# A change to a kernel

A Trainium2 kernel in raw Bass. Each change is traced through the code before it is run; then its result is given, and at the end why.

## The inputs

From the reference program:

~~~python
D_MODEL = 1024
BATCH = 1
SEQ = 512
DEPTH = 1
DEC_BATCH = 8
DEC_SEQ = 1
PAST_LEN = 4096
PAGE_SIZE = 128
D_CONV = D_MODEL // 2
D_RWKV = D_MODEL - D_CONV
D_MIX = D_CONV + D_RWKV
CONV_W = 31
HEAD_DIM = 64
N_HEADS = D_RWKV // HEAD_DIM
LORA_W = 64
LORA_A = 64
LORA_G = 160
D_SHIFT = 3 * D_RWKV + LORA_W + LORA_A + LORA_G
D_IN = 2 * D_CONV + D_SHIFT
V_COL = 2 * D_CONV + 2 * D_RWKV
GN_EPS = 64e-5
LN_EPS = 1e-5
N_EXPERTS = 64
D_EXPERT = 256
TOP_K = 8
N_GROUPS = 8
TOPK_GROUPS = 4
ROUTED_SCALE = 2.5
MOE_BLOCK = 128
ALPHA = (2.0 * DEPTH) ** 0.25
BETA = (8.0 * DEPTH) ** -0.25
kernel_name = "hymba_conformer_rwkv7_moe_deepnorm_step"
~~~

The reference program's inputs, by name, type and shape:

~~~text
x_prompt: float32 [1, 512, 1024]
x_sample: float32 [8, 1, 1024]
state_conv: float32 [1, 8, 30, 512]
state_shift: float32 [1, 8, 1824]
state_wkv: float32 [1, 8, 8, 64, 64]
w_in: float32 [1, 1024, 2848]
mu_shift: float32 [1, 1824]
conv_w: float32 [1, 31, 512]
conv_b: float32 [1, 512]
conv_ln_g: float32 [1, 512]
conv_ln_b: float32 [1, 512]
w0: float32 [1, 512]
w_up: float32 [1, 64, 512]
a0: float32 [1, 512]
a_up: float32 [1, 64, 512]
g_up: float32 [1, 160, 512]
k_k: float32 [1, 512]
k_a: float32 [1, 512]
r_k: float32 [1, 8, 64]
gn_g: float32 [1, 512]
gn_b: float32 [1, 512]
w_out: float32 [1, 1024, 1024]
ln1_g: float32 [1, 1024]
ln1_b: float32 [1, 1024]
router_w: float32 [1, 1024, 64]
router_bias: float32 [1, 64]
exp_gate: float32 [1, 64, 1024, 256]
exp_up: float32 [1, 64, 1024, 256]
exp_down: float32 [1, 64, 256, 1024]
sh_gate: float32 [1, 1024, 256]
sh_up: float32 [1, 1024, 256]
sh_down: float32 [1, 256, 1024]
ln2_g: float32 [1, 1024]
ln2_b: float32 [1, 1024]
~~~

## The kernel

This version passes the check below. Parts that the changes do not touch are left out, as marked.

~~~python
from contextlib import ExitStack
import concourse.bass as bass
from concourse import mybir
F32 = mybir.dt.float32
U32 = mybir.dt.uint32
BF16 = mybir.dt.bfloat16
ALU = mybir.AluOpType
ACT = mybir.ActivationFunctionType
AX = mybir.AxisListType.X
P = 128
D = 1024
KD = D // P
T = 512
B = 8
TT = T + B
HALF = TT // 2
TM = T // P
DC = 512
CT = DC // P
CW = 31
H = 8
N = 64
# ... lines 23 to 29 left out
E = 64
FE = 256
# ... lines 32 to 35 left out
NB = 4
SLOTS = 6
STEPS = 2 * NB
FIRST = 2
EXPERT_FLOATS = 3 * KD * FE
ALPHA = 2.0 ** 0.25
# ... lines 42 to 45 left out
TOK_TILES = [(i * P, P) for i in range(TM)] + [(T, B)]
NT = len(TOK_TILES)
# ... lines 48 to 56 left out
ZB = 2
# ... lines 58 to 67 left out
        self.eng, self.sem, self.state = eng, sem, state
# ... lines 69 to 73 left out
    t0, n = TOK_TILES[i]
    return slice(t0, t0 + n)
def place(m, at, *shape):
    size = 1
    for n in shape:
        size *= n
    assert at + size <= SLOTS * EXPERT_FLOATS
    names = "abcde"[:len(shape)]
    flat = m.w_exp[:, at:at + size]
    return flat.rearrange(f"p ({' '.join(names)}) -> p {' '.join(names)}", **dict(zip(names, shape)))
def view(t, at, *shape):
    size = 1
    for n in shape:
        size *= n
    names = "abcde"[:len(shape)]
    return t[:, at:at + size].rearrange(f"p ({' '.join(names)}) -> p {' '.join(names)}", **dict(zip(names, shape)))
# ... lines 90 to 95 left out
class Taps:
    def __init__(self, nc, m, ch):
        self.nc, self.m, self.ch = nc, m, ch
    def take(self, count):
        m = self.m
        for _ in range(count):
            i, j = m.taps_done // CW, m.taps_done % CW
            out, u = m.conv[:, i, 0:T], m.u_pad[:, i, j:j + T]
            w = m.params[:, i, j:j + 1]
            if j == 0:
                b = m.params[:, i, par("conv_b"):par("conv_b") + 1]
                self.ch.link(self.nc.vector.tensor_scalar(out, u, w, b, ALU.mult, ALU.add))
# ... lines 108 to 113 stand in the diff
        def ps(name, shape, dt=F32):
            return ctx.enter_context(nc.psum_tensor(name, shape, dt))
        def sem(name):
            m.spent.append(ctx_out.enter_context(nc.semaphore(name)))
            return m.spent[-1]
# ... lines 119 to 130 left out
        e_after = view(m.arena, m.AT_X1 + ZB * (1 + TT) + TT, T)
        cum = view(m.arena, m.AT_X1 + ZB * (1 + TT) + TT + T, T)
        a_dec = view(m.x_area, 0, CT, T)
        b_grown = view(m.x_area, CT * T, CT, T)
        k_grown = m.o_t[:].rearrange("p i t -> p (i t)")[:, 0:CT * T].rearrange("p (i t) -> p i t", i=CT)
        flat = m.inside[:].rearrange("p j h a t -> p (j h a t)")
# ... lines 137 to 143 stand in the diff
        sol_t = place(m, m.AT_KR + L * L, L, L)
        prod = place(m, m.AT_KR + 2 * L * L, L * L)
# ... lines 146 to 177 left out
        r_ready = sem("r_ready")
# ... lines 179 to 186 stand in the diff
        pairs_done = sem("pairs_done")
# ... lines 188 to 206 left out
        with nc.Block() as block:
            @block.sync
            def _(sp):
# ... lines 210 to 227 left out
                sp.wait_ge(sample_kept, 2 * CT)
# ... lines 229 to 252 stand in the diff
                for g in range(XT_GROUPS):
# ... lines 254 to 261 left out
                    if g == 0:
                        act.dma_start(par_rows[0:CW, :], m.conv_w).then_inc(small_loaded, 16)
                        for name in PARAMS:
                            act.dma_start(par_rows[par(name):par(name) + 1, :], m.vec[name]).then_inc(small_loaded, 16)
# ... lines 266 to 301 left out
                def square(i):
                    act.wait_ge(shifted, 2 * at_shift["k", i] + 2)
                    nc.scalar.activation(k_square, m.zs("k", i), ACT.Square,
                                         scale=m.params[:, i, par("k_k"):par("k_k") + 1]).then_inc(squared, 1)
# ... lines 306 to 381 left out
            def _(pe):
# ... lines 383 to 416 left out
                def col(c, halfway=None):
                    w = column(*COLS[c])[1]
                    pe.wait_ge(m.w_loaded[c % WB], 16 * (c // WB + 1))
                    if c >= 2:
                        pe.wait_ge(m.tile_taken, c - 1)
                    for k in range(KD):
                        if k == KD // 2 and halfway is not None:
                            halfway()
                        for b in range(2):
                            last = nc.tensor.matmul(banks(pz[0:w, c % 2, :])[:, b, :], m.w_col[:, c % WB, k, 0:w],
                                                    halves(m.x_t[:, k, :])[:, b, :], start=(k == 0), stop=(k == KD - 1))
                    last.then_inc(m.tile_projected, 1)
# ... lines 429 to 487 left out
                def read_inside(g):
                    j, odd = g // 2, g % 2
                    free(("in", g))
                    b = in_bank[g]
                    r = slice(N * odd, N * odd + N)
                    for i in range(CT):
                        for part in range(3):
                            for c in range(CM):
                                t = slice(j * P + L * c, j * P + L * (c + 1))
                                q = slice(L * c, L * (c + 1))
                                keys = (k_grown, k_grown, b_grown)[part]
                                reads = (a_dec, m.r_dec, m.r_dec)[part]
                                last = nc.tensor.matmul(pin[q, b, i, part, :], keys[r, i, t], reads[r, i, t], start=True, stop=True)
                    last.then_inc(inside_done, 1)
# ... lines 502 to 529 left out
                cv, u = at_col["v", 0], 3 * CT
# ... lines 531 to 538 left out
                read_inside(1)
                col(cv + 4, lambda: (turn_rows(u + 6), turn_rows(u + 7)))
                read_inside(2)
                read_inside(3)
# ... lines 543 to 554 stand in the diff
                ch = Chain(dve, m.vector_step, m.vector_count)
                taps = Taps(nc, m, ch)
# ... lines 557 to 582 left out
                def glu(i):
                    dve.wait_ge(m.tile_taken, at_col["glu_gate", i] + 1)
                    u = m.u_pad[:, i, CW - 1:CW - 1 + TT]
                    nc.vector.tensor_tensor(u, u, m.glu_sig[:], ALU.mult).then_inc(glu_used, 1)
                    dve.wait_ge(glu_used, i + 1)
# ... lines 588 to 626 left out
                def mask_inside(g):
                    j, odd = g // 2, g % 2
                    dve.wait_ge(inside_done, g + 1)
                    nc.vector.tensor_tensor(m.inside[:, j, odd::2], pin[:, in_bank[g]], mask[:].unsqueeze(1).broadcast_to([P, CT, 3, L]),
                                            ALU.mult).then_inc(inside_taken, 1)
# ... lines 632 to 655 left out
                for odd in range(2):
                    dve.wait_ge(pairs_done, odd + 1)
                    nc.vector.tensor_tensor(lower[:, odd::2, :], pairs[:, odd].rearrange("p j i t -> p (j i) t"),
                                            m.below[:].unsqueeze(1).broadcast_to([P, TM * CT, L]), ALU.mult).then_inc(pairs_taken, 1)
# ... lines 660 to 665 left out
                for t in range(1, L):
# ... lines 667 to 669 left out
                    ch.link(nc.vector.tensor_tensor(pr, sol_t[:, 0:t, 0:t], sys_n[:, t, 0:t].unsqueeze(1).broadcast_to([P, t, t]), ALU.mult))
                    last = nc.vector.tensor_reduce(sol_t[:, 0:t, t], pr, AX, ALU.add)
                    if t < L - 1:
# ... lines 673 to 686 stand in the diff
                constants(nc, m, consts_ready, all_consts)(pool)
                copy = nc.gpsimd.tensor_copy
                for i in range(CT):
# ... lines 690 to 692 left out
                    copy(m.sample_vec[:, 3, i, :], m.zs("k", i)[:, T:TT]).then_inc(sample_kept, 1)
                    pool.wait_ge(shifted, 2 * at_shift["r", i] + 2)
                    copy(m.sample_vec[:, 4, i, :], m.zs("r", i)[:, T:TT]).then_inc(sample_kept, 1)
# ... lines 696 to 699 left out
                for i in range(CT):
                    pool.wait_ge(shifted, 2 * at_shift["v", i] + 2)
                    copy(m.sample_vec[:, 5, i, :], m.zs("v", i)[:, T:TT]).then_inc(sample_kept, 1)
# ... lines 703 to 708 left out
        self.before = (q + 1) // 2
# ... lines 710 to 714 left out
def lists(nc, m, ctx_out):
    def sb(name, shape, dt=F32):
        return ctx_out.enter_context(nc.sbuf_tensor(name, shape, dt))
    def sem(name):
        return ctx_out.enter_context(nc.semaphore(name))
    m.x_area = sb("x_area", [P, KD * TT])
# ... lines 721 to 749 left out
        last = nc.tensor.matmul(pl[0:CAP, s % 2, 0:6], m.member[:, s % 2, i, :],
                                m.table[:, bass.ds(q, 1), i, :].rearrange("p o c -> p (o c)"),
                                start=(i == 0), stop=(i == NT - 1))
# ... lines 753 to 767 left out
def gather(nc, m, pool, job):
    q, s = job.q, job.s
    pool.wait_ge(m.rows_ready, 2 * q + 2)
    if job.has_before(NB):
        pool.wait_ge(m.x_turned, 2 * (q - NB + 1))
    pool.sem_inc(m.waits_over)
    nc.gpsimd.indirect_dma_start(m.x_list[:, s, :], None, m.scr_x1,
                                 bass.IndirectOffsetOnAxis(ap=m.row[:, job.l:job.l + 1], axis=0),
# ... lines 776 to 784 stand in the diff
    sp.dma_start(m.expert_down[s].rearrange("p j d -> p (j d)"), one_expert(m.exp_down, q)).then_inc(m.down_loaded[s], 16)
def recur_and_mix(nc, m, ctx_out):
    SLICE = 16
# ... lines 788 to 802 stand in the diff
    GONE = -3e38
    QD = D // 4
    with ExitStack() as ctx:
        def ps(name, shape, dt=F32):
            return ctx.enter_context(nc.psum_tensor(name, shape, dt))
        def sem(name):
            return ctx_out.enter_context(nc.semaphore(name))
# ... lines 810 to 813 left out
        st = place(m, m.UPPER, 32, N)
# ... lines 815 to 822 left out
        gate = view(m.arena, m.AT_X1 + DC, DC)
# ... lines 824 to 828 left out
        g_up1 = view(m.arena, m.AT_BUSY + 2 * DC, DC)[0:32]
        stat = view(m.arena, m.AT_BUSY + 3 * DC, 3, 4, H)
        s_a = view(m.arena, m.AT_BUSY + 3 * DC + 12 * H, 32)
# ... lines 832 to 838 stand in the diff
        ph = ps("ph", [P, 2, 1024])
# ... lines 840 to 844 left out
        py = pt
# ... lines 846 to 849 left out
        p_out = py[:, :, 0:DC // 2].rearrange("p two (i c) -> p two i c", i=CT)
        p_read = py[:, :, DC // 2:DC].rearrange("p b (i d t) -> p b i d t", i=CT, d=2)
        p_sum = ph[:, 1, :]
        w_out = m.w_out_half
# ... lines 854 to 861 stand in the diff
# ... lines 862 to 864 left out
            assert free[0] <= m.AT_X1
# ... lines 866 to 871 left out
        before = while_inverse_is_over(P)
# ... lines 873 to 881 left out
        scores, sel, top, eq, hit = (view(m.arena, 3 * TT + n * NT * E, NT * E) for n in range(5))
        scores, sel, hit = (ap.rearrange("p (i e) -> p i e", i=NT) for ap in (scores, sel, hit))
        top = top.rearrange("p (n k) -> p n k", k=8)
# ... lines 885 to 887 left out
# ... lines 888 to 908 stand in the diff
        read_done = sem("read_done")
        read_taken = sem("read_taken")
        move_done = sem("move_done")
# ... lines 912 to 914 left out
        y_done = sem("y_done")
        row_done = sem("row_done")
        row_taken = sem("row_taken")
# ... lines 918 to 932 left out
        conv_scaled = sem("conv_scaled")
# ... lines 934 to 948 left out
        x1_stored = sem("x1_stored")
# ... lines 950 to 953 left out
        m.first_sems.close()
# ... lines 955 to 961 left out
# ... lines 962 to 968 stand in the diff
        ROWS = [("col", 0), ("col", 1)]
        for n in range(NCH):
            ROWS += [("col", COLUMN[n])] if n in COLUMN else []
# ... lines 972 to 975 left out
        use = {r: n for n, r in enumerate(ROWS)}
        def rows(h):
            return slice(N * (h % 2), N * (h % 2) + N)
        def tile(pos):
            t0, n = TOK_TILES[ORDER[pos]]
# ... lines 981 to 992 left out
        def quarter(ap, c):
            return ap[32 * c:32 * c + B, 0:QD]
# ... lines 995 to 1000 stand in the diff
                sp.dma_start(gn_g[:], m.vec["gn_g"].broadcast_to([P, DC])).then_inc(gn_loaded, 16)
                sp.dma_start(gn_b[:], m.vec["gn_b"].broadcast_to([P, DC])).then_inc(gn_loaded, 16)
                for t in range(5):
                    sp.wait_ge(row_taken, use["tail", t] + 1)
# ... lines 1005 to 1011 left out
                sp.wait_ge(row_taken, use["col", 2 * LATE - 1] + 1)
                for c in range(2):
                    sp.dma_start(m.w_out_half[c][:], m.w_out[:, c * 512:(c + 1) * 512].rearrange("(k p) n -> p k n", p=P)).then_inc(m.w_out_loaded[c], 16)
                sp.wait_ge(sample_y_ready, 1)
                sp.dma_start(m.scr_y.rearrange("b (h two v) -> (b h two) v", two=2, v=32), s_y[:]).then_inc(sample_y_stored, 16)
                sp.wait_ge(sample_y_stored, 16)
                sp.dma_start(sample_y, m.scr_y).then_inc(sample_y_loaded, 16)
# ... lines 1019 to 1066 stand in the diff
                sp.wait_ge(tails_stored[0], 16 * 6)
                sp.wait_ge(tails_stored[1], 16 * 4)
            @block.gpsimd
            def _(pool):
                for spent in m.spent:
                    pool.sem_clear(spent)
# ... lines 1073 to 1093 left out
            def _(pe):
# ... lines 1095 to 1208 left out
                def turn_out(i):
                    pos = ORDER.index(i)
                    n = TOK_TILES[i][1]
                    row_free("out", i)
                    pe.wait_ge(o_ready, pos + 1)
                    for k in range(CT):
                        last = nc.tensor.transpose(pz[:, k * P:k * P + n], o_of(pos)[0:n, k * P:(k + 1) * P], m.ident[0:n, 0:n])
                    last.then_inc(row_done, 1)
# ... lines 1217 to 1288 left out
                for n in range(NCH):
# ... lines 1290 to 1309 left out
                    if n in TURN:
                        turn_out(ORDER[TURN[n]])
                    if n == CONV:
                        pe.wait_ge(conv_done, 1)
# ... lines 1314 to 1326 stand in the diff
                row_free("final", 0)
                pe.wait_ge(state_ready, NCH + 1)
                for h in range(H):
                    half = pz[0:N, h // 2 * N:(h // 2 + 1) * N] if h % 2 == 0 else pst[0:N, h // 2, :]
                    last = nc.tensor.transpose(half, state[rows(h), NCH % RING, h // 2, :], m.ident[rows(h), rows(h)])
                last.then_inc(row_done, 1)
# ... lines 1333 to 1392 left out
            def _(act):
# ... lines 1394 to 1430 left out
                def copy_out(i):
                    t0, n = TOK_TILES[i]
                    row("out", i)
                    nc.scalar.copy(m.o_t[:, :, t0:t0 + n],
                                   pz[:].rearrange("p (k t) -> p k t", k=CT)[:, :, 0:n]).then_inc(row_taken, 1)
                def square(pos):
                    i, t0, n = tile(pos)
                    act.wait_ge(centred, pos + 1)
                    if pos >= 1:
                        act.wait_ge(summed, pos)
                    nc.scalar.activation(y_sq[0:n, :], y_of(pos)[0:n, :], ACT.Square).then_inc(gn_squared, 1)
                def scale_bonus(pos):
                    i, t0, n = tile(pos)
                    if 2 <= i < TM:
                        act.wait_ge(row_done, use["out", i - 2] + 1)
                    if i == TM:
                        act.wait_ge(tails_stored[1], 16 * 4)
                    for h in range(H):
                        hc = slice(h * N, (h + 1) * N)
                        last = nc.scalar.activation(o_of(pos)[0:n, hc], m.v_rows[0:n, i, hc], ACT.Copy, scale=m.bonus[0:n, i, h:h + 1])
                    last.then_inc(bonus_scaled, 1)
# ... lines 1452 to 1478 left out
                for n in range(NCH):
# ... lines 1480 to 1504 left out
                    if n in TURN:
# ... lines 1506 to 1520 stand in the diff
                    act.wait_ge(conv_scaled, i + 1)
# ... lines 1522 to 1527 left out
                nc.scalar.copy(state_rows[:, 1::2, :], pst[0:N]).then_inc(row_taken, 1)
# ... lines 1529 to 1540 left out
                for i, (t0, n) in enumerate(TOK_TILES):
# ... lines 1542 to 1550 left out
                    for half in range(2):
                        act.wait_ge(x1_turned, 2 * i + half + 1)
                        nc.scalar.copy(x1_t[:, 4 * half:4 * half + 4, t0:t0 + n],
                                       pt[:, half, :].rearrange("p (k t) -> p k t", k=4)[:, :, 0:n]).then_inc(x1_t_ready, 1)
# ... lines 1555 to 1558 left out
                act.wait_ge(sample_state_ready, 2)
                for j in range(2):
# ... lines 1561 to 1563 left out
                    nc.scalar.activation(halves(sh_sig[:]), banks(ph[:, 1, :]), ACT.Sigmoid)
                    nc.scalar.copy(halves(sh_gate[:]), banks(ph[:, 1, :])).then_inc(sh_sig_ready, 1)
                    act.wait_ge(sh_done, 2 * j + 2)
                    nc.scalar.copy(halves(sh_h[:, j, :]), banks(ph[:, 0, :])).then_inc(sh_up_ready, 1)
# ... lines 1568 to 1580 stand in the diff
            def _(dve):
                ch = Chain(dve, m.vector_step, m.vector_count)
                taps = Taps(nc, m, ch)
                tt = nc.vector.tensor_tensor
                by_parity = lambda ap: ap.rearrange("p (i two c) -> p two i c", two=2, c=N)
                def centre(pos):
                    i, t0, n = tile(pos)
                    yv = by_parity(y_of(pos)[0:n, :])
                    mean = stat[0:n, slot(pos), 0, :].rearrange("p (two i) -> p two i", two=2)
                    if i < TM:
                        dve.wait_ge(y_done, i + 1)
                        src = p_out
                    else:
                        dve.wait_ge(sample_y_loaded, 16)
                        src = yv
                    ch.link(nc.vector.tensor_reduce(mean, src, AX, ALU.add))
                    ch.link(nc.vector.tensor_scalar(stat[0:n, slot(pos), 0, :], stat[0:n, slot(pos), 0, :], 1.0 / N, None, ALU.mult))
                    tt(yv, src, mean.unsqueeze(3).broadcast_to([n, 2, CT, N]), ALU.subtract).then_inc(centred, 1)
                def squares(pos):
                    n = tile(pos)[2]
                    dve.wait_ge(gn_squared, pos + 1)
                    nc.vector.tensor_reduce(stat[0:n, slot(pos), 1, :].rearrange("p (two i) -> p two i", two=2), by_parity(y_sq[0:n, :]), AX, ALU.add).then_inc(summed, 1)
# ... lines 1603 to 1606 left out
                def finish_out(pos):
                    i, t0, n = tile(pos)
                    yi, oi = y_of(pos)[0:n, :], o_of(pos)[0:n, :]
                    if pos == 0:
                        dve.wait_ge(gn_loaded, 32)
                    dve.wait_ge(normed, pos + 1)
                    ch.link(tt(yi, yi, gn_g[0:n, :], ALU.mult))
                    ch.link(tt(yi, yi, gn_b[0:n, :], ALU.add))
                    dve.wait_ge(bonus_scaled, pos + 1)
                    ch.link(tt(oi, oi, yi, ALU.add))
                    dve.wait_ge(row_taken, use["gate", i] + 1)
                    tt(oi, oi, gate[0:n, :], ALU.mult).then_inc(o_ready, 1)
# ... lines 1619 to 1649 left out
                def sample_state(part):
                    vs = slice(part * SLICE, (part + 1) * SLICE)
                    values = lambda ap: ap[:, vs].unsqueeze(2).broadcast_to([P, SLICE, N])
                    s = st[:, vs, :]
                    tt(s, s, keys(sv[:, 0, :]), ALU.mult)
                    ch.link(tt(outer_late, values(sval), keys(sv[:, 3, :]), ALU.mult))
                    ch.link(tt(s, s, outer_late, ALU.add))
                    ch.link(tt(outer_late, values(s_a), keys(sv[:, 2, :]), ALU.mult))
                    tt(s, s, outer_late, ALU.add).then_inc(sample_state_ready, 1)
                    dve.wait_ge(sample_state_ready, part + 1)
# ... lines 1660 to 1663 left out
                for n in range(NCH):
# ... lines 1665 to 1690 left out
                    if n == TAPS_OVER:
# ... lines 1692 to 1698 stand in the diff
                        last.then_inc(conv_centred, 1)
                    if n in SUM:
                        squares(SUM[n])
                    dve.wait_ge(step_done, n + 1)
                    tt(new, new, pst[:], ALU.add).then_inc(state_ready, 1)
                def layer_norm(i, n):
# ... lines 1705 to 1710 left out
                    for c in range(2):
                        cs = slice(c * 512, (c + 1) * 512)
# ... lines 1713 to 1723 left out
                    ch.link(nc.vector.reciprocal(aggr[0:n, 3:4], aggr[0:n, 2:3]))
# ... lines 1725 to 1736 stand in the diff
                    dve.wait_ge(conv_gated, i + 1)
                    tt(m.conv[:, i, :], m.conv[:, i, :], sq[:, i, :], ALU.mult).then_inc(conv_ready, 1)
                squares(4)
# ... lines 1740 to 1747 left out
                dve.wait_ge(ln_loaded, 32)
# ... lines 1749 to 1757 stand in the diff
                sel_g = sel[:].rearrange("p i (g e) -> p (i g) e", g=G)
                for g in range(NT * G):
                    last = nc.vector.max(top[:, g, :], sel_g[:, g, :])
# ... lines 1761 to 1793 left out
                for part in range(3):
                    col = m.table[:, :, :, 3 + part]
# ... lines 1796 to 1812 left out
                def residual(i):
# ... lines 1814 to 1827 stand in the diff
                    if i < FIRST:
                        read_list(nc, m, dve, Job(i), pt)
                        build_member(nc, m, dve, Job(FIRST + i))
def experts(nc, m, ctx_out):
    x_list, weight, row = m.x_list, m.weight, m.row
    gathered, added, x_turned, weight_ready, waits_over = m.gathered, m.added, m.x_turned, m.weight_ready, m.waits_over
    with ExitStack() as ctx:
        def sb(name, shape, dt=F32):
            return ctx.enter_context(nc.sbuf_tensor(name, shape, dt))
        def ps(name, shape, dt=F32):
            return ctx.enter_context(nc.psum_tensor(name, shape, dt))
        def sem(name):
            return ctx_out.enter_context(nc.semaphore(name))
# ... lines 1841 to 1853 left out
        y_done = sem("y_list_done")
# ... lines 1855 to 1916 left out
        def weigh_act(act, job):
            q, s = job.q, job.s
            act.wait_ge(y_done, 2 * q + 1)
# ... lines 1920 to 1923 left out
        def weigh_dve(dve, job):
            q, s = job.q, job.s
            dve.wait_ge(y_done, 2 * q + 2)
# ... lines 1927 to 1930 left out
        def add_rows(pool, job):
# ... lines 1932 to 1937 left out
            nc.gpsimd.indirect_dma_start(m.scr_f, bass.IndirectOffsetOnAxis(ap=row[:, job.l:job.l + 1], axis=0), y_list[:, s % 2, :], None,
                                         bounds_check=TT - 1, oob_is_err=False, compute_op=ALU.add).then_inc(added[s % 2], 16)
# ... lines 1940 to 1955 stand in the diff
# ... lines 1956 to 1967 left out
            def _(dve):
# ... lines 1969 to 1983 left out
# ... lines 1984 to 1989 stand in the diff
# ... lines 1990 to 1998 left out
            def _(act):
# ... lines 2000 to 2005 stand in the diff
                    if q + 2 < E:
                        copy_turned(act, Job(q + 2))
# ... lines 2008 to 2015 stand in the diff
# ... lines 2016 to 2018 left out
def overflow(nc, m, ctx_out):
    with ExitStack() as ctx:
        def sb(name, shape, dt=F32):
            return ctx.enter_context(nc.sbuf_tensor(name, shape, dt))
        def ps(name, shape, dt=F32):
            return ctx.enter_context(nc.psum_tensor(name, shape, dt))
        def sem(name):
            return ctx_out.enter_context(nc.semaphore(name))
        w_gu = (m.expert_gate[0], m.expert_up[0])
        w_down = m.expert_down[0]
        place = sb("place", [P, NT])
# ... lines 2030 to 2055 left out
        y_done = sem("o_y_done")
# ... lines 2057 to 2156 left out
def finish(nc, m, ctx_out):
    with ExitStack() as ctx:
        def sb(name, shape, dt=F32):
            return ctx.enter_context(nc.sbuf_tensor(name, shape, dt))
        def sem(name):
            return ctx_out.enter_context(nc.semaphore(name))
# ... lines 2163 to 2263 left out
def kernel_program(nc, a, outs):
# ... lines 2265 to 2274 left out
    m.vec = {n: a[n] if n != "r_k" else a[n].rearrange("l h n -> l (h n)")
             for n in PARAMS + ["gn_g", "gn_b", "ln1_g", "ln1_b", "ln2_g", "ln2_b", "router_bias"]}
# ... lines 2277 to 2289 left out
    m.new_wkv_s = outs[7].rearrange("l b h (two v) k -> (l b h two) (v k)", two=2)
    m.scr_lower = nc.dram_tensor("scr_lower", (P, L * L), F32).ap()
    m.scr_solved = nc.dram_tensor("scr_solved", (P, L * L), F32).ap()
    m.scr_sample = nc.dram_tensor("scr_sample", (6, B, DC), F32).ap()
    m.scr_y = nc.dram_tensor("scr_y", (B, DC), F32).ap()
    m.scr_x1 = nc.dram_tensor("scr_x1", (TT + CAP, D), F32).ap()
    m.scr_f = nc.dram_tensor("scr_f", (TT + CAP, D), F32).ap()
    m.MAX_JOBS = -(-TT // CAP)
    m.EXTRA = TT * K // CAP
    with ExitStack() as top:
        def sb(name, shape, dt=F32):
            return top.enter_context(nc.sbuf_tensor(name, shape, dt))
        m.vector_step = top.enter_context(nc.semaphore("vector_step"))
        m.vector_count = [0]
        m.pool_step = top.enter_context(nc.semaphore("pool_step"))
# ... lines 2305 to 2310 stand in the diff
        m.eps_gn = sb("eps_gn", [P, 1])
# ... lines 2312 to 2327 left out
        m.expert_up = [place(m, at(s, 1), KD, FE) for s in range(SLOTS)]
        m.expert_down = [place(m, at(s, 2), 2, D) for s in range(SLOTS)]
        m.UPPER = 2 * EXPERT_FLOATS
        m.AT_ROWS = KD * TT
# ... lines 2332 to 2338 stand in the diff
        m.down_loaded = [top.enter_context(nc.semaphore(f"down_loaded{i}")) for i in range(SLOTS)]
        m.w_out_loaded = [top.enter_context(nc.semaphore(f"w_out_loaded{i}")) for i in range(2)]
        m.x_again_loaded = [top.enter_context(nc.semaphore(f"x_again_loaded{i}")) for i in range(2)]
        m.w_loaded = [top.enter_context(nc.semaphore(f"w_loaded{i}")) for i in range(WB)]
        m.tile_projected = top.enter_context(nc.semaphore("tile_projected"))
# ... lines 2344 to 2349 stand in the diff
            size = 1
# ... lines 2351 to 2362 left out
        with ExitStack() as mid:
# ... lines 2364 to 2368 left out
            m.arena = mid.enter_context(nc.sbuf_tensor("arena", [P, m.AT_X1 + NT * D], F32))
# ... lines 2370 to 2400 left out
            m.zs = lambda kind, i: place(m, homes[kind, i], TT)
            prepare(nc, m, m.first_sems)
            recur_and_mix(nc, m, top)
        m.ln2_g = sb("ln2_g", [P, D])
# ... lines 2405 to 2410 stand in the diff
        "conv_ln_g", "conv_ln_b", "w0", "w_up", "a0", "a_up", "g_up", "k_k", "k_a", "r_k", "gn_g", "gn_b", "w_out",
        "ln1_g", "ln1_b", "router_w", "router_bias", "exp_gate", "exp_up", "exp_down", "sh_gate", "sh_up", "sh_down",
        "ln2_g", "ln2_b"]
_OUTS = [(1, T, D), (B, 1, D), (1, 1, CW - 1, DC), (1, 1, DS), (1, 1, H, N, N), (1, B, CW - 1, DC), (1, B, DS),
# ... lines 2415 to 2431 left out
~~~

## The check

Each version is built for the chip and then run in the instruction-level simulator with its race detector on. The run must end, and the outputs must be finite and agree with the reference within bounds. A version can fail by a data race, a semaphore race, a deadlock, NaN or inf, wrong values, a read of memory that it has not written, or a refusal by the build. The simulator fills memory that was never written with NaN and refuses most reads of bytes that still belong to an earlier tile.

## Change 1, to the kernel above

~~~diff
--- before.py
+++ after.py
@@ -108,6 +108,9 @@
             else:
                 self.ch.link(self.nc.vector.scalar_tensor_tensor(out, u, w, out, ALU.mult, ALU.add))
             m.taps_done += 1
+def store_sample(sp, m, s):
+    sp.wait_ge(m.sample_copied, s + 1)
+    sp.dma_start(m.scr_sample[s], m.sample_rows[s % 2]).then_inc(m.sample_stored[s % 2], 16)
 def prepare(nc, m, ctx_out):
     SETS = TM * H
     with ExitStack() as ctx:
@@ -137,7 +140,7 @@
         kk, kb = flat[:, 0:TT], flat[:, TT:2 * TT]
         e_inverse, b_end = flat[:, 2 * TT:2 * TT + T], flat[:, 2 * TT + T:2 * TT + 2 * T]
         lower = place(m, m.AT_KR + (2 * CT + 1) * TT, SETS, L)
-        sample_rows = (cum[0:B, :], e_after[0:B, :])
+        m.sample_rows = (cum[0:B, :], e_after[0:B, :])
         k_square = lower.rearrange("p s t -> p (s t)")[:, 0:TT]
         mask = place(m, m.AT_KR + (2 * CT + 1) * TT + SETS * L, 3, L)
         sys_n = place(m, m.AT_KR, L, L)
@@ -179,8 +182,8 @@
         bonus_in = sem("bonus_in")
         bonus_done = sem("bonus_done")
         sample_turned = sem("sample_turned")
-        sample_copied = sem("sample_copied")
-        sample_stored = [sem(f"sample_stored{b}") for b in range(2)]
+        sample_rows = m.sample_rows
+        sample_copied, sample_stored = m.sample_copied, m.sample_stored
         bonus_taken = sem("bonus_taken")
         turned = sem("turned")
         turned_taken = sem("turned_taken")
@@ -229,24 +232,14 @@
                 sp.dma_start(sys_n.rearrange("p t j -> p (t j)"), m.scr_lower).then_inc(sys_loaded, 16)
                 for c in range(at_col["v", 3] + 1, NCOL):
                     load_col(c)
-                def store_sample(s):
-                    sp.wait_ge(sample_copied, s + 1)
-                    sp.dma_start(m.scr_sample[s], sample_rows[s % 2]).then_inc(sample_stored[s % 2], 16)
-                store_sample(0)
-                store_sample(1)
+                store_sample(sp, m, 0)
+                store_sample(sp, m, 1)
                 sp.wait_ge(solved, 1)
                 sp.dma_start(m.scr_solved, sol_t.rearrange("p j t -> p (j t)")).then_inc(sol_stored, 16)
                 sp.wait_ge(sol_stored, 16)
                 for c in range(CM):
                     sp.dma_start(m.inverse[L * c:L * (c + 1), :, :],
                                  m.scr_solved.rearrange("(s c) (j t) -> c j s t", c=CM, j=L)[c]).then_inc(sol_loaded, 16)
-                for s in range(2, 6):
-                    store_sample(s)
-                for b in range(2):
-                    sp.wait_ge(sample_stored[b], 16 * 3)
-                for half in range(2):
-                    sp.dma_start(m.sv[half::2, :, :], m.scr_sample[0:5].rearrange("s b (h n) -> (b h) s n", n=N)).then_inc(m.sample_loaded, 16)
-                sp.dma_start(m.sval[:], m.scr_sample[5].rearrange("b (h two v) -> (b h two) v", two=2, v=32)).then_inc(m.sample_loaded, 16)
                 sp.wait_ge(sol_loaded, 16 * CM)
             @block.scalar
             def _(act):
@@ -543,12 +536,11 @@
                 pe.wait_ge(sample_kept, 3 * CT)
                 pe.wait_ge(pairs_taken, 2)
                 turn_samples(0)
-                col(cv + 5)
                 read_inside(4)
+                col(cv + 5, lambda: read_inside(5))
                 turn_samples(2)
-                read_inside(5)
+                read_inside(6)
                 turn_samples(4)
-                read_inside(6)
                 read_inside(7)
             @block.vector
             def _(dve):
@@ -673,14 +665,12 @@
                         ch.link(last)
                 last.then_inc(solved, 1)
                 mask_inside(3)
+                mask_inside(4)
+                taps.take(5)
+                mask_inside(5)
+                mask_inside(6)
+                glu(3)
                 taps.take(1)
-                mask_inside(4)
-                taps.take(2)
-                mask_inside(5)
-                taps.take(2)
-                mask_inside(6)
-                taps.take(2)
-                glu(3)
                 mask_inside(7)
             @block.gpsimd
             def _(pool):
@@ -776,9 +766,11 @@
                                  bounds_check=TT - 1, oob_is_err=False).then_inc(m.gathered[s], 16)
 def one_expert(w, q):
     return w[bass.ds(q, 1)].rearrange("o p n -> p (o n)")
-def load_gate_up(sp, m, q):
+def load_gate(sp, m, q):
     s = q % SLOTS
     sp.dma_start(m.expert_gate[s].rearrange("p k f -> p (k f)"), one_expert(m.exp_gate, q)).then_inc(m.gate_loaded[s], 16)
+def load_up(sp, m, q):
+    s = q % SLOTS
     sp.dma_start(m.expert_up[s].rearrange("p k f -> p (k f)"), one_expert(m.exp_up, q)).then_inc(m.up_loaded[s], 16)
 def load_down(sp, m, q):
     s = q % SLOTS
@@ -788,15 +780,15 @@
     RING = 2 * CM
     SETS = 3
     ORDER = [0, 1, 2, TM, 3]
-    CENTRE = {5: 0, 9: 1, 13: 2, 14: 3}
-    SQUARE = {7: 0, 10: 1, 14: 2, 15: 3}
-    SUM = {8: 0, 11: 1, 15: 2}
-    ROOT = {9: 0, 12: 1}
-    INVERT = {9: 0, 13: 1}
-    NORMALISE = {10: 0, 14: 1}
-    FINISH = {11: 0, 15: 1}
-    TURN = {12: 0}
-    SCALE = {10: 0, 13: 1, 14: 2, 15: 3}
+    CENTRE = {6: 0, 10: 1, 14: 2, 15: 3}
+    SQUARE = {7: 0, 11: 1, 15: 2}
+    SUM = {8: 0, 12: 1}
+    ROOT = {9: 0, 13: 1}
+    INVERT = {10: 0, 14: 1}
+    NORMALISE = {11: 0, 15: 1}
+    FINISH = {13: 0}
+    TURN = {14: 0}
+    SCALE = {9: 0, 13: 1, 15: 3}
     TAPS_OVER = 10
     CONV = 11
     BIG = 1e30
@@ -832,7 +824,7 @@
         s_y = view(m.arena, m.AT_BUSY + 3 * DC + 12 * H + 32, 32)
         s_keys = view(m.arena, m.AT_BUSY + 3 * DC + 12 * H + 64, 2, N)
         s_dots = view(m.arena, m.AT_BUSY + 3 * DC + 12 * H + 64 + 2 * N, 2)
-        outer_late = place(m, m.AT_ROWS + 2 * TM * DC, SLICE, N)
+        outer_late = view(m.arena, m.AT_X1 + TM * D, SLICE, N)
         sv, sval = m.sv, m.sval
         state_rows = pushed[0:N, :].rearrange("v (h k) -> v h k", h=H)
         sq = view(m.arena, m.AT_TAIL, CT, TT)
@@ -854,8 +846,8 @@
         x_rows = m.x_again
         x1 = view(m.arena, m.AT_X1, NT, D)
         x1_t = view(m.x_area, 0, KD, TT)
-        ln_g = place(m, m.AT_KR + 6 * DC, D)
-        ln_b = place(m, m.AT_KR + 6 * DC + D, D)
+        ln_g = place(m, m.AT_KR + KD * FE, D)
+        ln_b = place(m, m.AT_KR + KD * FE + D, D)
         free = [m.AT_INVERSE]
         def while_inverse_is_over(*shape):
             at, size = free[0], 1
@@ -888,21 +880,24 @@
         halfs = m.member[:].rearrange("p a i c -> p (a i c)")
         before_b, ones_b = halfs[:, 0:P], halfs[:, P:2 * P]
         hit_b = halfs[:, 2 * P:2 * P + NT * E].rearrange("p (i e) -> p i e", i=NT)
-        f0 = m.x_area[:, 2 * D:4 * D].rearrange("p (b d) -> p b d", b=2)
+        f_sample = m.x_area[0:B, 2 * D:3 * D]
         cnt = m.cnt
+        def early_sem(name):
+            m.spent_later.append(m.second_sems.enter_context(nc.semaphore(name)))
+            return m.spent_later[-1]
         gn_loaded = sem("gn_loaded")
         g_up_loaded = sem("g_up_loaded")
         state_loaded = sem("state_loaded")
         sample_state_ready = sem("sample_state_ready")
         sample_state_stored = sem("sample_state_stored")
-        sample_y_ready = sem("sample_y_ready")
-        sample_y_stored = sem("sample_y_stored")
-        sample_y_loaded = sem("sample_y_loaded")
+        sample_y_ready = early_sem("sample_y_ready")
+        sample_y_stored = early_sem("sample_y_stored")
+        sample_y_loaded = early_sem("sample_y_loaded")
         tails_stored = [sem(f"tails_stored{b}") for b in range(2)]
-        push_done = sem("push_done")
-        push_taken = sem("push_taken")
-        w1_done = sem("w1_done")
-        w1_taken = sem("w1_taken")
+        push_done = early_sem("push_done")
+        push_taken = early_sem("push_taken")
+        w1_done = early_sem("w1_done")
+        w1_taken = early_sem("w1_taken")
         w2_done = sem("w2_done")
         w2_taken = sem("w2_taken")
         read_part = sem("read_part")
@@ -962,7 +957,7 @@
         sh_h_ready = sem("sh_h_ready")
         f_done = sem("f_done")
         f_taken = sem("f_taken")
-        f_stored = [sem(f"f_stored{i}") for i in range(2)]
+        m.f_stored = [sem(f"f_stored{i}") for i in range(NT)]
         late = COLS[NCOL - LATE:]
         COLUMN = {1: 2, 3: 3}
         SHIFT = {2: 0, 5: 1}
@@ -995,6 +990,13 @@
         with nc.Block() as block:
             @block.sync
             def _(sp):
+                for s in range(2, 6):
+                    store_sample(sp, m, s)
+                for b in range(2):
+                    sp.wait_ge(m.sample_stored[b], 16 * 3)
+                for half in range(2):
+                    sp.dma_start(m.sv[half::2, :, :], m.scr_sample[0:5].rearrange("s b (h n) -> (b h) s n", n=N)).then_inc(m.sample_loaded, 16)
+                sp.dma_start(m.sval[:], m.scr_sample[5].rearrange("b (h two v) -> (b h two) v", two=2, v=32)).then_inc(m.sample_loaded, 16)
                 sp.dma_start(st.rearrange("p v k -> p (v k)"), m.state_wkv).then_inc(state_loaded, 16)
                 sp.dma_start(g_up0[:], m.g_up[0:P, :]).then_inc(g_up_loaded, 16)
                 sp.dma_start(g_up1[:], m.g_up[P:LG, :]).then_inc(g_up_loaded, 16)
@@ -1019,48 +1021,67 @@
                 sp.wait_ge(w2_done, TM)
                 sp.dma_start(router_w[:], m.router_w.rearrange("(k p) n -> p k n", p=P)).then_inc(loaded, 16)
                 sp.dma_start(router_b[:], m.vec["router_bias"].broadcast_to([P, E])).then_inc(loaded, 16)
+                sp.wait_ge(move_done, 2 * TM)
                 for i in range(2):
-                    if i == 0:
-                        sp.wait_ge(move_done, 2 * TM)
                     sp.dma_start(x_rows[:, i, :], m.x_prompt[i * P:(i + 1) * P, :]).then_inc(x_loaded[i], 16)
+                load_up(sp, m, 1)
+                load_down(sp, m, 0)
+                sp.wait_ge(y_done, TM)
                 sp.wait_ge(state_ready, NCH + 1)
                 sp.dma_start(ln_g[:], m.vec["ln1_g"].broadcast_to([P, D])).then_inc(ln_loaded, 16)
                 sp.dma_start(ln_b[:], m.vec["ln1_b"].broadcast_to([P, D])).then_inc(ln_loaded, 16)
-                sp.wait_ge(y_done, TM)
                 sp.dma_start(sh_w[1], m.sh_up.rearrange("(k p) n -> p k n", p=P)).then_inc(sh_loaded, 16)
                 sp.dma_start(sh_d, m.sh_down.rearrange("(k p) n -> p k n", p=P)).then_inc(sh_loaded, 16)
+                load_down(sp, m, 3)
                 sp.wait_ge(row_taken, use["final", 0] + 1)
                 sp.dma_start(m.new_wkv_p.rearrange("h v k -> v h k"), state_rows).then_inc(final_stored, 16)
                 sp.wait_ge(spent_cleared, 1)
                 sp.wait_ge(bonus_scaled, NT)
                 sp.dma_start(sh_w[0], m.sh_gate.rearrange("(k p) n -> p k n", p=P)).then_inc(sh_loaded, 16)
-                for i in range(2, NT):
+                def load_x(i):
                     t0, n = TOK_TILES[i]
                     sp.wait_ge(x_used, i - 1)
                     src = m.x_prompt[t0:t0 + n, :] if i < TM else m.x_sample
                     sp.dma_start(x_rows[0:n, i % 2, :], src).then_inc(x_loaded[i % 2], 16)
-                for i, (t0, n) in enumerate(TOK_TILES):
+                def store_x1(i):
+                    t0, n = TOK_TILES[i]
                     sp.wait_ge(x1_ready, i + 1)
                     sp.dma_start(m.scr_x1[t0:t0 + n, :], x1[0:n, i, :]).then_inc(x1_stored, 16)
+                sp.wait_ge(row_taken, use["gate", 3] + 1)
+                sp.wait_ge(conv_scaled, CT)
+                load_down(sp, m, 1)
+                load_x(2)
+                store_x1(0)
                 sp.dma_start(m.scr_f[TT:TT + CAP, :], x1[0:CAP, 0, :]).then_inc(x1_stored, 16)
                 sp.dma_start(m.scr_x1[TT:TT + CAP, :], x1[0:CAP, 0, :]).then_inc(x1_stored, 16)
-                for q in (0, 3, 1, 2):
-                    if q == 1:
-                        sp.wait_ge(sample_state_ready, 2)
-                        sp.dma_start(m.new_wkv_s, st.rearrange("p v k -> p (v k)")).then_inc(sample_state_stored, 16)
-                        sp.wait_ge(sample_state_stored, 16)
-                    load_gate_up(sp, m, q)
-                    load_down(sp, m, q)
+                sp.wait_ge(row_done, use["out", 3] + 1)
+                load_gate(sp, m, 3)
+                load_x(3)
+                store_x1(1)
+                load_x(TM)
+                store_x1(2)
+                sp.wait_ge(sample_state_ready, 2)
+                sp.dma_start(m.new_wkv_s, st.rearrange("p v k -> p (v k)")).then_inc(sample_state_stored, 16)
+                store_x1(3)
                 sp.wait_ge(mixed, NT)
-                load_gate_up(sp, m, NB)
+                load_gate(sp, m, 0)
+                load_up(sp, m, 0)
+                store_x1(TM)
+                load_gate(sp, m, 1)
+                load_up(sp, m, 2)
+                load_down(sp, m, 2)
+                sp.wait_ge(sample_state_stored, 16)
+                load_gate(sp, m, 2)
+                load_up(sp, m, 3)
+                load_gate(sp, m, NB)
+                load_up(sp, m, NB)
                 load_down(sp, m, NB)
                 sp.wait_ge(sh_done, 4)
-                load_gate_up(sp, m, SLOTS - 1)
+                load_gate(sp, m, SLOTS - 1)
+                load_up(sp, m, SLOTS - 1)
                 sp.wait_ge(f_done, NT)
                 load_down(sp, m, SLOTS - 1)
                 sp.wait_ge(x1_stored, 16 * (NT + 2))
-                sp.wait_ge(f_stored[0], 16 * 3)
-                sp.wait_ge(f_stored[1], 16 * 2)
                 sp.wait_ge(final_stored, 16)
                 sp.wait_ge(sample_state_stored, 16)
                 sp.wait_ge(m.state_stored, 16)
@@ -1314,13 +1335,12 @@
                         pe.wait_ge(w1_taken, TM)
                         pe.wait_ge(w2_taken, TM)
                         conv_sums(m.conv, mean_done)
-                    if n == CONV + 3:
+                    if n == CONV + 4:
                         pe.wait_ge(conv_squared, 1)
                         conv_sums(sq, var_done)
-                turn_out(1)
                 outputs(TM - 1)
                 pe.wait_ge(spent_cleared, 1)
-                mix_part(0, 0)
+                mix_part(0, 0, lambda: turn_out(1))
                 gates(2)
                 pe.wait_ge(conv_rooted, 1)
                 mix_part(1, 0)
@@ -1506,15 +1526,17 @@
                         copy_out(ORDER[TURN[n]])
                     if n in SCALE:
                         scale_bonus(SCALE[n])
-                    if n == CONV + 2:
+                    if n == CONV + 3:
                         act.wait_ge(conv_centred, 1)
                         for i in range(CT):
                             last = nc.scalar.activation(sq[:, i, :], m.conv[:, i, :], ACT.Square)
                         last.then_inc(conv_squared, 1)
                 act.wait_ge(var_done, 1)
                 nc.scalar.activation(halves(ln_scale), banks(p_sum), ACT.Sqrt, bias=m.eps_ln[:]).then_inc(conv_rooted, 1)
+                copy_out(1)
+                scale_bonus(2)
+                square(3)
                 root(2)
-                copy_out(1)
                 normalise(2)
                 copy_gate(2)
                 for i in range(CT):
@@ -1568,13 +1590,12 @@
                 def store_f(i):
                     t0, n = TOK_TILES[i]
                     act.wait_ge(f_taken, 2 * (i + 1))
-                    act.dma_start(m.scr_f[t0:t0 + n, :], f0[0:n, i % 2, :]).then_inc(f_stored[i % 2], 16)
+                    act.dma_start(m.scr_f[t0:t0 + n, :], x1[0:n, i, :]).then_inc(m.f_stored[i], 16)
                 for i in range(TM):
                     store_f(i)
                 act.wait_ge(f_done, NT)
-                act.wait_ge(f_stored[TM % 2], 16 * (TM // 2))
                 for c in range(4):
-                    last = nc.scalar.copy(f0[0:B, TM % 2, QD * c:QD * (c + 1)], quarter(ph[:, TM % 2, :], c))
+                    last = nc.scalar.copy(f_sample[:, QD * c:QD * (c + 1)], quarter(ph[:, TM % 2, :], c))
                 last.then_inc(sample_moved, 1)
                 store_f(TM)
             @block.vector
@@ -1692,7 +1713,7 @@
                         taps.take(CT * CW - m.taps_done)
                         ch.link(tt(m.conv[:, :, T:TT], m.u_pad[:, :, CW - 1 + T:CW - 1 + TT], m.params[:, :, CW - 1:CW].broadcast_to([P, CT, B]), ALU.mult))
                         tt(m.conv[:, :, T:TT], m.conv[:, :, T:TT], m.conv_sum[:], ALU.add).then_inc(conv_done, 1)
-                    if n == CONV + 1:
+                    if n == CONV + 2:
                         dve.wait_ge(mean_done, 1)
                         for i in range(CT):
                             last = tt(halves(m.conv[:, i, :]), halves(m.conv[:, i, :]), banks(p_sum), ALU.subtract)
@@ -1725,12 +1746,14 @@
                     ch.link(nc.vector.tensor_scalar(x1[0:n, i, :], x1[0:n, i, :], aggr[0:n, 0:1], aggr[0:n, 3:4], ALU.subtract, ALU.mult))
                     ch.link(nc.vector.tensor_tensor(x1[0:n, i, :], x1[0:n, i, :], ln_g[0:n, :], ALU.mult))
                     nc.vector.tensor_tensor(x1[0:n, i, :], x1[0:n, i, :], ln_b[0:n, :], ALU.add).then_inc(x1_ready, 1)
+                squares(2)
+                finish_out(1)
                 dve.wait_ge(conv_rooted, 1)
                 ch.link(nc.vector.reciprocal(ln_scale, ln_scale))
                 for i in range(CT):
                     tt(m.conv[:, i, :], m.conv[:, i, :], ln_scale, ALU.mult).then_inc(conv_scaled, 1)
+                centre(4)
                 invert(2)
-                centre(4)
                 squares(3)
                 finish_out(2)
                 for i in range(CT):
@@ -1749,9 +1772,8 @@
                 dve.wait_ge(o_ready, NT)
                 for i, (_, n) in enumerate(TOK_TILES):
                     layer_norm(i, n)
-                    if i == 2:
-                        sample_state(0)
-                sample_state(1)
+                    if i in (1, 2):
+                        sample_state(i - 1)
                 dve.wait_ge(scores_ready, 1)
                 dve.wait_ge(loaded, 16 * 2)
                 ch.link(nc.vector.tensor_tensor(sel[:], scores[:], router_b[:].unsqueeze(1).broadcast_to([P, NT, E]), ALU.add))
@@ -1814,14 +1836,14 @@
                     n = TOK_TILES[i][1]
                     if i < TM:
                         dve.wait_ge(f_done, i + 1)
-                        if i >= 2:
-                            dve.wait_ge(f_stored[i % 2], 16 * (i // 2))
+                        if i == 0:
+                            dve.wait_ge(x1_stored, 16 * (NT + 2))
                     else:
                         dve.wait_ge(sample_moved, 2)
                     for c in range(2):
                         cs = slice(c * 512, (c + 1) * 512)
-                        out = ph[0:n, i % 2, cs] if i < TM else f0[0:n, i % 2, cs]
-                        nc.vector.scalar_tensor_tensor(f0[0:n, i % 2, cs], x1[0:n, i, cs], ALPHA, out,
+                        out = ph[0:n, i % 2, cs] if i < TM else f_sample[:, cs]
+                        nc.vector.scalar_tensor_tensor(x1[0:n, i, cs], x1[0:n, i, cs], ALPHA, out,
                                                        ALU.mult, ALU.add).then_inc(f_taken, 1)
                 for i in range(NT):
                     residual(i)
@@ -1940,16 +1962,17 @@
         with nc.Block() as block:
             @block.sync
             def _(sp):
-                sp.dma_start(m.ln2_g[:], m.vec["ln2_g"].broadcast_to([P, D])).then_inc(m.ln2_loaded, 16)
-                sp.dma_start(m.ln2_b[:], m.vec["ln2_b"].broadcast_to([P, D])).then_inc(m.ln2_loaded, 16)
                 for q in range(SLOTS, E):
                     sp.wait_ge(gu_done, q - SLOTS + 1)
-                    load_gate_up(sp, m, q)
+                    load_gate(sp, m, q)
+                    load_up(sp, m, q)
                     if q > SLOTS:
                         sp.wait_ge(y_done, 2 * (q - SLOTS))
                         load_down(sp, m, q - 1)
                 sp.wait_ge(y_done, 2 * (E - SLOTS))
                 load_down(sp, m, E - 1)
+                sp.dma_start(m.ln2_g[:], m.vec["ln2_g"].broadcast_to([P, D])).then_inc(m.ln2_loaded, 16)
+                sp.dma_start(m.ln2_b[:], m.vec["ln2_b"].broadcast_to([P, D])).then_inc(m.ln2_loaded, 16)
             @block.tensor
             def _(pe):
                 for q in range(2):
@@ -1984,6 +2007,8 @@
                 for q in range(FIRST, AHEAD):
                     read_list(nc, m, dve, Job(q), pl)
                 build_member(nc, m, dve, Job(AHEAD))
+                for i in range(NT):
+                    dve.wait_ge(m.f_stored[i], 16)
                 gate_mul(dve, Job(0))
                 for q in range(E):
                     if q + AHEAD < E:
@@ -2000,6 +2025,8 @@
                 for q in range(2):
                     copy_turned(act, Job(q))
                 gate_act(act, Job(0))
+                for i in range(NT):
+                    act.wait_ge(m.f_stored[i], 16)
                 for q in range(E):
                     if q + 1 < E:
                         gate_act(act, Job(q + 1))
@@ -2008,8 +2035,12 @@
                     weigh_act(act, Job(q))
             @block.gpsimd
             def _(pool):
+                for spent in m.spent_later:
+                    pool.sem_clear(spent)
                 for q in range(FIRST, AHEAD):
                     gather(nc, m, pool, Job(q))
+                for i in range(NT):
+                    pool.wait_ge(m.f_stored[i], 16)
                 for q in range(E):
                     if q + AHEAD < E:
                         gather(nc, m, pool, Job(q + AHEAD))
@@ -2305,6 +2336,8 @@
         m.pool_count = [0]
         m.first_sems = ExitStack()
         m.spent = []
+        m.second_sems = ExitStack()
+        m.spent_later = []
         m.ident = sb("ident", [P, P])
         m.ones = sb("ones", [P, P])
         m.eps_ln = sb("eps_ln", [P, 1])
@@ -2332,7 +2365,7 @@
         m.AT_LORA = m.AT_ROWS + 3 * TM * DC
         m.AT_COL = m.UPPER + 2 * D
         m.AT_KR = m.AT_COL + WB * KD * P
-        m.x_again = place(m, m.AT_ROWS + TM * DC, 2, D)
+        m.x_again = place(m, EXPERT_FLOATS, 2, D)
         m.w_out_half = [place(m, m.AT_COL, KD, 512), place(m, 0, KD, 512)]
         m.gate_loaded = [top.enter_context(nc.semaphore(f"gate_loaded{i}")) for i in range(SLOTS)]
         m.up_loaded = [top.enter_context(nc.semaphore(f"up_loaded{i}")) for i in range(SLOTS)]
@@ -2344,6 +2377,8 @@
         m.tile_taken = top.enter_context(nc.semaphore("tile_taken"))
         m.state_stored = top.enter_context(nc.semaphore("state_stored"))
         m.sample_loaded = top.enter_context(nc.semaphore("sample_loaded"))
+        m.sample_copied = top.enter_context(nc.semaphore("sample_copied"))
+        m.sample_stored = [top.enter_context(nc.semaphore(f"sample_stored{b}")) for b in range(2)]
         m.taps_done = 0
         spare_at = [NB * EXPERT_FLOATS]
         def in_spare(*shape):
@@ -2405,6 +2440,7 @@
         m.ln2_b = sb("ln2_b", [P, D])
         m.ln2_loaded = top.enter_context(nc.semaphore("ln2_loaded"))
         experts(nc, m, top)
+        m.second_sems.close()
         overflow(nc, m, top)
         finish(nc, m, top)
 _INS = ["x_prompt", "x_sample", "state_conv", "state_shift", "state_wkv", "w_in", "mu_shift", "conv_w", "conv_b",
~~~

### Trace

1. Hunks in order.
 - `store_sample` becomes a module function on `m.sample_rows`, `m.sample_copied`, `m.sample_stored`.
 - In `prepare`, SP keeps stores 0 and 1. Stores 2 to 5, the two `sample_stored` waits and the `sv`/`sval` loads leave.
 - PE and DVE tails of `prepare`: `read_inside`, `mask_inside`, `taps`, `glu(3)` reordered.
 - `load_gate_up` splits into `load_gate` and `load_up`.
 - Schedule dictionaries for centring, squares, scale, turn change.
 - `outer_late`, `ln_g`, `ln_b`, `x_again` move; `f0` becomes `f_sample` plus in-place `x1`.
 - `early_sem` puts seven semaphores in `second_sems`, cleared by Pool in `experts`.
 - `f_stored` becomes five semaphores on `m`.
 - SP of `recur_and_mix` begins with stores 2 to 5 and the `sv` loads; its load/store tail is reordered.
 - PE, ACT, DVE: `turn_out(1)`, `copy_out(1)`, `scale_bonus(2)`, `square(3)`, `squares(2)`, `finish_out(1)`, `centre(4)`, `sample_state` move.
 - `experts`: `ln2` loads go last; DVE, ACT and Pool wait for `f_stored`.
 - `m.sample_copied` and `m.sample_stored` are created on `top`.

2. Buffers of the sample rows. `m.sample_rows = (cum[0:B, :], e_after[0:B, :])` has two entries, and sample s goes out of `sample_rows[s % 2]`. Samples 0, 2, 4 share entry 0; samples 1, 3, 5 share entry 1. The copy of sample 4 must therefore follow the completion of store 2, and that of sample 5 the completion of store 3.

3. Where are the six copies made? PE still runs `turn_samples(0)`, `turn_samples(2)`, `turn_samples(4)` inside `prepare`. The copies out of PSUM are in left-out lines. Before the change, SP in `prepare` ran `store_sample(5)`, which waits `sample_copied >= 6`, and `sample_copied` was a `prepare`-local name put in `m.spent`. So all six increments came from `prepare` code. No hunk moves a copy to the next block, and `prepare` keeps the local aliases `sample_rows`, `sample_copied`, `sample_stored`, now unused by its SP code, which points to unchanged hidden lines on the copying engine.

4. What do those copies wait for? Entry 0 is rewritten while a DMA reads it, so the version that passes a race detector must order copy 4 after store 2. The semaphore that store 2 raises is `sample_stored[0]`: store 0 gives 16, store 2 gives 32, store 4 gives 48. Copy 2 needs 16, copy 4 needs 32. The Trainium skill's DMA page says only the full completion increment shows that a DMA has finished, so no issue order can stand in for that wait. The exact wait line is left out, but this ordering cannot come from elsewhere: SP posts nothing else between store 2 and store 4 except `sample_stored`.

5. After the change, by hand. SP in `prepare`: store 0 and store 1 issue, giving `sample_stored` = 16, 16. It then waits `solved`, stores and loads the inverse, waits `sol_loaded`, and ends. Copies 2 and 3 pass with 16. Copy 4 needs `sample_stored[0] >= 32`. Store 2 is now the first instruction of SP in the next block.

6. Can SP reach that next block while the copying engine still waits? The question is whether the block end joins the engines. In the second block Pool begins with `for spent in m.spent: pool.sem_clear(spent)` with no wait before it, and these semaphores include ones PE, ACT, DVE and SP wait on in `prepare`. The passing kernel could not clear them unless every engine had left `prepare`. Likewise SP's closing `sp.wait_ge(sol_loaded, 16 * CM)` serves readers in the next block only if the block end joins. So all engines meet between blocks.

7. Hence the cycle: copy 4 waits for store 2; store 2 sits behind the block end; the block end waits for the engine that holds copy 4. Had copy 4 no wait at all, it would overwrite sample 2 before it is stored, but step 4 excludes this for the base version. PE's `turn_samples(4)` may stall too if its bank waits for copies; that only adds waiters.

8. Is it avoidable through `m.sample_stored` being preset or cleared? It is created once on `top`, and no printed line increments it apart from `store_sample`. No escape.

9. Semaphore lifetime. The moved pair is off `m.spent`, so Pool's clear does not touch it while SP waits on it in block two. The seven `early_sem` ones are cleared at the start of `experts`, after the join, and `second_sems.close()` follows. That is orderly.

10. Weight placement. EXPERT_FLOATS is 3*8*256 = 6144. `x_again` now fills 6144 to 8192, the gate of slot 1. `load_up(1)` takes 8192 to 10240, `load_down(0)` 4096 to 6144, and `w_out_half[1]` 0 to 4096. None of these overlap; `load_gate(1)` and `load_gate(0)` follow `mixed >= NT`. Whether older data at 8192 is dead after `move_done >= 2 * TM` and `w2_done` rests partly on left-out lines.

11. `bonus_scaled` order. ACT now scales pos 0, 1, 3, then 2. `finish_out(2)` waits for 3, which pos 3's increment can meet. It also waits `normed >= 3`, and `normalise(2)` follows `scale_bonus(2)` on ACT. ScalarE's queue is strict FIFO per the skill's PSUM page, and `normed` is raised by an instruction behind the scaling; the count alone is off, the second wait covers it.

12. `outer_late` at `AT_X1 + 4096`, 16*64 = 1024 floats, is exactly `x1[:, 4, :]`. `sample_state(0)` and `(1)` run after `layer_norm` 1 and 2, before `layer_norm(4)` writes rows 0 to 7 there. DVE owns both uses in the printed code.

13. In-place residual. `dve.wait_ge(x1_stored, 16 * (NT + 2))` precedes the first rewrite of `x1`: five tile stores plus two padding stores make 7*16. The stores are then covered in `experts` by `f_stored` waits on DVE, ACT and Pool; the `ln2` loads write outside `arena` only if allocation allows, and now come late, after `y_done`, which depends on the waited engines.

14. Recur's SP order: `store_x1(2)` needs `layer_norm(2)`, and `sample_state_ready >= 2` follows that same call on DVE. No cycle there.

15. Weighing. The two-entry sample buffer with stores 2 to 5 behind the block boundary stops `prepare` on every schedule, before any later item can matter. The remaining doubt is the unseen wait line, whose absence would give a race instead. The forecast is a hang: ACT or whichever engine copies sample 4 never sees `sample_stored[0]` reach 32.

Verdict before the run: it deadlocks (chance of passing: 5 in 100).

### Result

The version deadlocked.

~~~text
DeadlockException: Deadlock detected!
simulate(): machine quiescent with 6 timeline(s) still parked — deadlock:
  Core 0: PL waits for PE, PE waits for PL.
  The program has branches, so an instruction said to be still to come may never run.
  Core 0: PL is stuck at I-2137 (EventSemaphore, just before kernel.py:1093): barrier_Pool_Activation_PE_DVE_SP_gather (Sem96) is 3 and must be >= 4. PE I-5322 (Drain, just after kernel.py:1407) would add 1, but comes 1860 instructions after I-2131, where PE is stuck; 16 more instructions would add to it.
  Core 0: PE is stuck at I-2131 (EventSemaphore, just before kernel.py:1126): barrier_Pool_Activation_PE_DVE_SP_release (Sem97) is 0 and must be >= 1. PL I-2138 (EventSemaphore, just before kernel.py:1093) would add 4, but comes 1 instruction after I-2137, where PL is stuck; 4 more instructions would add to it.
  Core 0: DVE is stuck at I-2133 (EventSemaphore, just before kernel.py:1681): barrier_Pool_Activation_PE_DVE_SP_release (Sem97) is 0 and must be >= 1. PL I-2138 (EventSemaphore, just before kernel.py:1093) would add 4, but comes 1 instruction after I-2137, where PL is stuck; 4 more instructions would add to it.
  Core 0: ACT is stuck at I-355 (TensorCopy, kernel.py:326): sample_stored0 (Sem133) is 16 and must be >= 32. SP I-2143 (DMACopy, kernel.py:113) would add 16, but comes 2 instructions after I-2135, where SP is stuck; 1 more instruction would add to it.
  ... the rest is left out
~~~

## Trying a fix

Step 7 found this cycle. ACT at kernel.py:326 sees `sample_stored0` at 16, needing 32; the missing 16 are SP's I-2143, behind I-2135 where SP is stuck. Stores 2 and 3 must be issued in `prepare`; stores 4 and 5, which free no later copy, can stay moved.

~~~diff
--- before.py
+++ after.py
@@ -241,4 +241,6 @@
                     sp.dma_start(m.inverse[L * c:L * (c + 1), :, :],
                                  m.scr_solved.rearrange("(s c) (j t) -> c j s t", c=CM, j=L)[c]).then_inc(sol_loaded, 16)
+                for s in range(2, 4):
+                    store_sample(sp, m, s)
                 sp.wait_ge(sol_loaded, 16 * CM)
             @block.scalar
@@ -991,5 +993,5 @@
             @block.sync
             def _(sp):
-                for s in range(2, 6):
+                for s in range(4, 6):
                     store_sample(sp, m, s)
                 for b in range(2):
~~~

Both stored counts reach 32 before the block ends, so ACT can copy samples 4 and 5; the second block brings them to 48, which its waits still expect. Stores 4 and 5 read `cum` and `e_after` beyond the barrier, where left-out views of the `AT_X1` range may overwrite them too early. The reordered second block has not yet run either, so another fault may show. Chance of passing: 58 in 100.

The patched version passed the check.

The pass confirms that stores 2 and 3 before the barrier remove the cycle, and that no race was found on the stores left after it; the patched version was not run on a chip. The patch cures the fault, adding no wait. It gives up the move for stores 2 and 3 only. The early overwrite of `cum` and `e_after` that the try feared was a guess at left-out views; the printed `x1` covers both ranges, and the check found no write to them that comes too early. The change's other hunks passed together and are not proven one by one.

## Why change 1 failed

An increment behind a barrier cannot release a wait in front of it. The rule follows from the code and the message. Before the change, stores 2 to 5 issued inside `prepare`, in the same block as the copy that waits for store 2; no copy waits for stores 4 and 5. A chip would hang too, since the Trainium skill's page on debugging hangs names unsatisfiable semaphore waits as a cause; not run.

The trace in hindsight. The forecast was right. Step 7 decided it, resting on steps 4 to 6.

Step 3 inferred that the copies stay in `prepare` and step 4 inferred their wait, both across left-out lines; step 15 left the engine open, and step 6 inferred the join from Pool's unguarded clears. The message settles the wait, the engine, which is ACT, and the existence of the barrier. Step 10 left part of the placement open on left-out lines; the patched version keeps that placement, and it passed the check.

To carry over. When work that raises a semaphore is moved past a block end that all engines join, list the waits on that semaphore that stay before it: every increment that such a wait needs must still be issued before the barrier. For stores that free a buffer, those waits belong to the reuses of the buffer that remain before the block end.
